# A change to a kernel

A Trainium2 kernel in Tile. Each change is traced through the code before it is run; then its result is given, and at the end why.

## The inputs

From the reference program:

~~~python
D_MODEL = 1024
BATCH = 1
SEQ = 512
DEPTH = 2
N_MIXERS = 3
GLA_HEADS = 4
GLA_DK = D_MODEL // 2 // GLA_HEADS
GLA_DV = D_MODEL // GLA_HEADS
GLA_RANK = 16
GLA_NORMALIZER = 16.0
GLA_CHUNK = 64
GLA_IN = 2 * GLA_HEADS * GLA_DK + 2 * GLA_HEADS * GLA_DV + GLA_RANK
GDN_HEADS = 8
GDN_DK = D_MODEL // GDN_HEADS
GDN_DV = D_MODEL // GDN_HEADS
GDN_CONV = 4
GDN_CHUNK = 64
GDN_CONV_CH = 2 * GDN_HEADS * GDN_DK + GDN_HEADS * GDN_DV
GDN_IN = GDN_CONV_CH + GDN_HEADS * GDN_DV + 2 * GDN_HEADS
SG_WIDTH = D_MODEL
SG_GROUPS = 8
SG_CHUNK = 128
D_FF = ((8 * D_MODEL // 3 + 127) // 128) * 128
FFN_CONV = 3
LN_EPS = 1e-5
RMS_EPS = 1e-6
ALPHA = (2 * DEPTH) ** 0.25
BETA = (8 * DEPTH) ** -0.25
N_GLA_LAYERS = len(range(0, DEPTH, N_MIXERS))
N_GDN_LAYERS = len(range(1, DEPTH, N_MIXERS))
N_SGU_LAYERS = len(range(2, DEPTH, N_MIXERS))
kernel_name = "hybrid_gla_gdn_sgu_convffn_deepnorm"
~~~

The reference program's inputs, by name, type and shape:

~~~text
x: float32 [1, 512, 1024]
gla_w_in: float32 [1, 1024, 3088]
gla_w_gk2: float32 [1, 16, 512]
gla_b_gk: float32 [1, 512]
gla_norm_w: float32 [1, 256]
gla_w_out: float32 [1, 1024, 1024]
gdn_w_in: float32 [1, 1024, 4112]
gdn_conv_w: float32 [1, 4, 3072]
gdn_a_log: float32 [1, 8]
gdn_dt_bias: float32 [1, 8]
gdn_norm_w: float32 [1, 128]
gdn_w_out: float32 [1, 1024, 1024]
sg_w_in: float32 [0, 1024, 2048]
sg_ln_g: float32 [0, 1024]
sg_ln_b: float32 [0, 1024]
sg_w_sp: float32 [0, 8, 128, 128]
sg_b_sp: float32 [0, 8, 128]
sg_w_out: float32 [0, 1024, 1024]
ffn_w_in: float32 [2, 1024, 5632]
ffn_conv_w: float32 [2, 3, 5632]
ffn_w_out: float32 [2, 2816, 1024]
ln_g: float32 [2, 2, 1024]
ln_b: float32 [2, 2, 1024]
~~~

## The kernel

This version passes the check below. Parts that the changes do not touch are left out, as marked.

~~~python
from contextlib import ExitStack
import concourse.bass as bass
import concourse.tile as tile
from concourse import mybir
from concourse.masks import make_identity
from concourse._compat import with_exitstack
F32 = mybir.dt.float32
F32R = mybir.dt.float32r
I32 = mybir.dt.int32
U8 = mybir.dt.uint8
AF = mybir.ActivationFunctionType
ALU = mybir.AluOpType
P = 128
D = 1024
S = 512
NTB = S // P
NC = D // P
DFF = 2816
NF = DFF // P
GH = 4
DH = 8
H0 = 32
ALPHA = 4.0 ** 0.25
LN_EPS = 1e-5
RMS_EPS = 1e-6
GLA_SCALE = 128.0 ** -0.5
GDN_SCALE = 128.0 ** -0.5
NEG = -1.0e30
CHUNKS = ((0, 12), (12, 22))
SLOTS = 53
RAWB = 3
WB = 4
LOOKAHEAD = 2
TAIL = 3
HEADSTART = 3
def c4(t):
    return t.rearrange("p (c i) -> p c i", c=4)
def blk(i, n=P):
    return slice(i * n, i * n + n)
class Trunk:
    def __init__(self, ctx, tc):
        self.tc = tc
        self.nc = nc = tc.nc
        self.n = 0
        ec = ctx.enter_context
        self.cp = ec(tc.tile_pool(name="const", bufs=1))
        self.mp = ec(tc.tile_pool(name="mem", bufs=SLOTS))
        self.wp = ec(tc.tile_pool(name="wts", bufs=WB))
        self.sp = ec(tc.tile_pool(name="small", bufs=4))
        self.pp = ec(tc.tile_pool(name="ps", bufs=8, space=bass.MemoryType.PSUM))
        self.dp = ec(tc.tile_pool(name="scratch", bufs=1, space=bass.MemoryType.DRAM))
        self.ident = self.keep([P, P], "ident")
        make_identity(nc, self.ident)
        self.one = self.keep([P, 1], "one")
        nc.gpsimd.memset(self.one, 1.0)
        self.reset = self.keep([P, S], "reset")
        nc.gpsimd.memset(self.reset, 1.0)
        nc.gpsimd.memset(c4(self.reset)[:, :, 0:1], 0.0)
        self.xh = self.keep([P, NC, S], "xh", F32R)
        self.xl = self.keep([P, NC, S], "xl", F32R)
        self.h = None
        self.plan = []
        self.issued = 0
        self.taken = 0
        self.spent = 0
        self.ready = []
        self.clk = 0.0
        self.tasks = []
        self.flags = {}
    def uid(self, s):
        self.n += 1
        return f"{s}_{self.n}"
    def slot(self, s, dt=F32):
        return self.mp.tile([P, S], dt, name=self.uid(s), tag="slot")
    def psum(self, s):
        return self.pp.tile([P, S], F32, name=self.uid(s), tag="bank")
    def small(self, shape, s, dt=F32, bufs=None):
        return self.sp.tile(shape, dt, name=self.uid(s), tag=s, bufs=bufs)
    def keep(self, shape, s, dt=F32):
        return self.cp.tile(shape, dt, name=self.uid(s), tag=s)
    def spawn(self, gen, delay=0.0):
        self.tasks.append([self.clk + delay, gen])
    def set(self, name, delay=0.0):
        self.flags[name] = self.clk + delay
    def is_set(self, name):
        return name in self.flags and self.flags[name] <= self.clk
    def until(self, name):
        while not self.is_set(name):
            yield 0.4
    def pump(self):
        for t in list(self.tasks):
            if t[0] <= self.clk:
                try:
                    t[0] = self.clk + next(t[1])
                except StopIteration:
                    self.tasks.remove(t)
    def idle(self):
        self.clk = max(self.clk + 0.1, min(t[0] for t in self.tasks))
        self.pump()
    def wait(self, *names):
        while not all(self.is_set(x) for x in names):
            if not self.tasks:
                self.clk += 0.5
            else:
                self.idle()
    def drain(self):
        while self.tasks:
            self.idle()
    def mm(self, out, a, b, start=True, stop=True):
        n = 1
        for d in b.shape[1:]:
            n *= d
        self.clk += n * (0.000424 if b.dtype == F32R else 0.00167)
        self.nc.tensor.matmul(out, a, b, start=start, stop=stop)
    def tr(self, out, a, n=P):
        self.clk += 0.11
        self.nc.tensor.transpose(out, a, self.ident[:n, :n])
    def tr4(self, out, a):
        for j in range(4):
            self.tr(out[:, blk(j)], a[:, blk(j)])
    def mm4(self, out, a, b):
        for j in range(4):
            self.mm(out[:, blk(j)], a[:, blk(j)], b[:, blk(j)])
    def plan_fm(self, w, col):
        self.plan.append(("fm", w, col))
    def plan_tm(self, w, row, n, col):
        self.plan.append(("tm", w, row, n, col))
    def plan_pad(self, pieces):
        self.plan.append(("pad", pieces))
    def plan_out(self, w, row, n):
        for hf in range(2):
            for cp in range((n + 1) // 2):
                self.plan_tm(w, row + 2 * cp * P, min(2, n - 2 * cp), hf * S)
    def issue(self, item):
        nc = self.nc
        raw = self.wp.tile([P, 1024], F32, name=self.uid("raw"), tag="raw", bufs=RAWB)
        wh = self.wp.tile([P, 1024], F32R, name=self.uid("wh"), tag="wh")
        wl = self.wp.tile([P, 1024], F32R, name=self.uid("wl"), tag="wl")
        used = 1024
        if item[0] == "fm":
            _, w, col = item
            nc.sync.dma_start(
                raw.rearrange("p (c f) -> p c f", c=NC),
                w[:, col:col + P].rearrange("(c p) f -> p c f", p=P))
        elif item[0] == "tm":
            _, w, row, n, col = item
            used = n * S
            nc.sync.dma_start(
                raw[:, :used].rearrange("p (j f) -> p j f", j=n),
                w[row:row + n * P, col:col + S].rearrange("(j p) f -> p j f", p=P))
        else:
            nc.gpsimd.memset(raw, 0.0)
            r3 = raw.rearrange("p (c f) -> p c f", c=NC)
            for w, col, n, at in item[1]:
                nc.sync.dma_start(
                    r3[:, :, at:at + n],
                    w[:, col:col + n].rearrange("(c p) f -> p c f", p=P))
        nc.scalar.copy(wh[:, :used], raw[:, :used])
        nc.vector.tensor_sub(wl[:, :used], raw[:, :used], wh[:, :used])
        return wh, wl
    def prefetch(self):
        limit = min(len(self.plan), self.taken + LOOKAHEAD, self.spent + WB)
        while self.issued < limit:
            self.ready.append(self.issue(self.plan[self.issued]))
            self.issued += 1
    def weight(self):
        self.taken += 1
        self.prefetch()
        return self.ready.pop(0)
    def spend(self, n=1):
        self.spent += n
        self.prefetch()
    def fm_mms(self, ps, w, lo, hi):
        wh, wl = (t.rearrange("p (c f) -> p c f", c=NC) for t in w)
        o = ps[:, lo:hi]
        for c in range(NC):
            xh, xl = self.xh[:, c, lo:hi], self.xl[:, c, lo:hi]
            self.mm(o, wh[:, c, :], xh, c == 0, False)
            self.mm(o, wh[:, c, :], xl, False, False)
            self.mm(o, wl[:, c, :], xh, False, c == NC - 1)
            if c % 2:
                self.pump()
    def fm_items(self, items):
        start = 0 if all(self.is_set(("x", tb)) for tb in range(NTB)) else HEADSTART
        first = items[:start]
        ws = [self.weight() for _ in first]
        banks = [self.psum("fm") for _ in first]
        for half in range(2 if first else 0):
            self.wait(("x", 2 * half), ("x", 2 * half + 1))
            for i, f in enumerate(first):
# ... lines 191 to 194 left out
        for f in items[start:]:
# ... lines 196 to 199 left out
            f(ps)
    def tm_terms(self, ps, ah, al, wh, wl, first, last):
        self.mm(ps, ah, wh, first, False)
        self.mm(ps, ah, wl, False, False)
        self.mm(ps, al, wh, False, last)
    def tm_half(self, a, n, tail, done):
        npair = (n + 1) // 2
        ps = [self.psum("tm") for _ in range(NTB)]
        def terms(tb, cp, wh, wl):
            for j in range(min(2, n - 2 * cp)):
                c = 2 * cp + j
                self.tm_terms(ps[tb], *a(c, tb), wh[:, blk(j, S)], wl[:, blk(j, S)], c == 0, c == n - 1)
            self.pump()
        for cp in range(npair - tail):
            w = self.weight()
            for tb in range(NTB):
                terms(tb, cp, *w)
            self.spend()
        ws = [self.weight() for _ in range(tail)]
        for tb in range(NTB):
            for i in range(tail):
                terms(tb, npair - tail + i, *ws[i])
                if tb == NTB - 1:
                    self.spend()
            done(tb, ps[tb])
    def x_tm(self, done):
        a = lambda c, tb: (self.xh[:, c, blk(tb)], self.xl[:, c, blk(tb)])
        self.tm_half(a, NC, 1, done)
    def out_proj(self, a, n, first, final):
        nc = self.nc
        for hf in range(2):
            def done(tb, ps, hf=hf):
                h = self.h[tb][hf]
                if first:
                    nc.vector.scalar_tensor_tensor(h, h, ALPHA, ps, ALU.mult, ALU.add)
                else:
                    nc.vector.tensor_add(h, h, ps)
                if final is not None:
                    if hf == 0:
                        self.st[tb] = self.small([P, 2, 6], "ln_st")
                    nc.vector.bn_stats(self.st[tb][:, hf, :], h)
                    if hf == 1:
                        self.spawn(final(tb))
                        self.pump()
            self.st = self.st if hf else [None] * NTB
            self.tm_half(a, n, TAIL if (hf == 1 and final is not None) else 1, done)
    def split_out(self, dst_h, dst_l, src):
        self.nc.scalar.copy(dst_h, src)
        self.nc.vector.tensor_sub(dst_l, src, dst_h)
    def rsqrt(self, y, x, n):
        nc = self.nc
        t = self.small([P, n], f"rs_t{n}", bufs=2)
        yi = y.bitcast(I32)
        nc.vector.tensor_single_scalar(yi, x.bitcast(I32), 1, op=ALU.logical_shift_right)
        nc.vector.tensor_scalar(yi, yi, -1.0, float(0x5F3759DF), op0=ALU.mult, op1=ALU.add)
        nc.vector.tensor_scalar_mul(x, x, -0.5)
        for _ in range(3):
            nc.vector.tensor_mul(t, y, x)
            nc.vector.tensor_mul(t, t, y)
            nc.vector.scalar_tensor_tensor(y, t, 1.5, y, ALU.add, ALU.mult)
    def columns(self, pieces, s):
        nc = self.nc
        total = sum(n for _, n in pieces)
        out = self.keep([P, total], s)
        at = 0
        for rows, n in pieces:
            r = self.slot("rows")
            nc.gpsimd.dma_start(r[:n, :P], rows)
            ps = self.psum("cols")
            self.tr(ps[:, :n], r[:n, :P], n)
            nc.vector.tensor_copy(out[:, at:at + n], ps[:, :n])
            at += n
        return out
    def load_x(self, x):
        self.h = [[None, None] for _ in range(NTB)]
        for tb in range(NTB):
            for hf in range(2):
                t = self.slot("h")
                self.nc.scalar.dma_start(t, x[blk(tb), blk(hf, S)])
                self.h[tb][hf] = t
        for tb in range(NTB):
            for hf in range(2):
                ps = self.psum("xT")
                self.tr4(ps, self.h[tb][hf])
                xs = (slice(None), slice(4 * hf, 4 * hf + 4), blk(tb))
                self.split_out(self.xh[xs], self.xl[xs], c4(ps))
            self.set(("x", tb))
    def ln_begin(self, li, g, b):
        self.li = li
        self.gb = []
        for src in (g, b):
            for hf in range(2):
                t = self.slot("gb")
                self.nc.gpsimd.dma_start(t, src[blk(hf, S)].partition_broadcast(P))
                self.gb.append(t)
        for tb in range(NTB):
            self.flags.pop(("x", tb), None)
    def ln_stats(self, tb):
        nc = self.nc
        mv = self.small([P, 2], "ln_mv")
        nc.vector.bn_aggr(mv, self.st[tb])
        var = self.small([P, 1], "ln_var")
        nc.vector.tensor_scalar_add(var, mv[:, 1:2], LN_EPS)
        rs = self.small([P, 1], "ln_rs")
        self.rsqrt(rs, var, 1)
        return mv, rs
    def ln(self, tb, spill=False):
        nc = self.nc
        gb, li, h = self.gb, self.li, self.h[tb]
        mv, rs = self.ln_stats(tb)
        nb = self.small([P, 1], "ln_nb")
        nc.vector.scalar_tensor_tensor(nb, mv[:, 0:1], -1.0, rs, ALU.mult, ALU.mult)
        nc.scalar.activation(h[0], h[0], AF.Identity, bias=nb, scale=rs)
        nc.vector.tensor_scalar(h[1], h[1], mv[:, 0:1], rs, op0=ALU.subtract, op1=ALU.mult)
        yield 3.6
        for hf in range(2):
            ps = self.psum("xT")
            self.tr4(ps, h[hf])
            xf = self.slot("xf")
            for j in range(4):
                c = li * NC + 4 * hf + j
                nc.scalar.activation(xf[:, blk(j)], ps[:, blk(j)], AF.Identity,
                                     bias=self.lb[:, c:c + 1], scale=self.lg[:, c:c + 1])
            xs = (slice(None), slice(4 * hf, 4 * hf + 4), blk(tb))
            nc.vector.tensor_copy(self.xh[xs], c4(xf))
            nc.vector.tensor_sub(self.xl[xs], c4(xf), self.xh[xs])
            yield 1.5
        self.set(("x", tb), 1.5)
        yield 12.0
        for hf in range(2):
            nc.vector.tensor_mul(h[hf], h[hf], gb[hf])
            nc.vector.tensor_add(h[hf], h[hf], gb[2 + hf])
            if spill:
                nc.gpsimd.dma_start(self.hd[blk(tb), blk(hf, S)], h[hf])
            yield 5.0
        if spill:
            self.h[tb] = None
    def ln_out(self, tb, out):
        nc = self.nc
        gb, h = self.gb, self.h[tb]
        mv, rs = self.ln_stats(tb)
        for hf in range(2):
            nc.vector.scalar_tensor_tensor(h[hf], h[hf], mv[:, 0:1], gb[hf], ALU.subtract, ALU.mult)
            nc.vector.scalar_tensor_tensor(h[hf], h[hf], rs, gb[2 + hf], ALU.mult, ALU.add)
            nc.sync.dma_start(out[blk(tb), blk(hf, S)], h[hf])
        yield 0.0
    def unspill(self):
        self.h = [[None, None] for _ in range(NTB)]
        for hf in range(2):
            for tb in range(NTB):
                t = self.slot("h")
                self.nc.gpsimd.dma_start(t, self.hd[blk(tb), blk(hf, S)])
                self.h[tb][hf] = t
    def ffn_plan(self, w_in, w_out):
        for f0, f1 in CHUNKS:
            for f in range(f0, f1):
                self.plan_fm(w_in, f * P)
                self.plan_fm(w_in, DFF + f * P)
            self.plan_out(w_out, f0 * P, f1 - f0)
    def ffn_conv(self, ps, cw, b):
        nc = self.nc
        a = self.slot("conv")
        tap = lambda k: cw[:, k * 2 * NF + b:k * 2 * NF + b + 1]
        nc.scalar.activation(a, ps, AF.Identity, scale=tap(2))
        for d in (1, 2):
            nc.vector.scalar_tensor_tensor(a[:, d:], ps[:, :S - d], tap(2 - d), a[:, d:], ALU.mult, ALU.add)
        return a
    def ffn(self, cw, li, g, b, final):
        nc = self.nc
        for ci, (f0, f1) in enumerate(CHUNKS):
            gs, act, items = [], {}, []
            for f in range(f0, f1):
                def gate(ps, f=f):
                    a = self.ffn_conv(ps, cw, f)
                    nc.scalar.activation(a, a, AF.Gelu)
                    act[f] = a
                def up(ps, f=f):
                    u = self.ffn_conv(ps, cw, NF + f)
                    nc.vector.tensor_mul(u, u, act.pop(f))
                    t = self.slot("gh", F32R), self.slot("gl", F32R)
                    self.split_out(*t, u)
                    gs.append(t)
                items += [gate, up]
            self.fm_items(items)
            last = ci == len(CHUNKS) - 1
            if last:
                self.drain()
                self.ln_begin(li, g, b)
            a = lambda c, tb: (gs[c][0][:, blk(tb)], gs[c][1][:, blk(tb)])
            self.out_proj(a, f1 - f0, ci == 0, final if last else None)
    def split_y(self, y, tb, hf, src):
        ps = self.psum("yT")
        self.tr4(ps, src)
        y[tb][hf] = t = self.slot("yh", F32R), self.slot("yl", F32R)
        self.split_out(*t, ps)
    def gates(self, nw, width, sg):
        nc = self.nc
        r = S // width
        for hf in range(2):
            def done(tb, ps, hf=hf):
                t = self.slot("sg")
                nc.scalar.activation(t, ps, AF.Silu)
                t3 = t.rearrange("p (r d) -> p r d", r=r)
                nc.vector.tensor_mul(t3, t3, nw.unsqueeze(1).to_broadcast([P, r, width]))
                sg[tb][hf] = t
                self.set(("sg", tb, hf), 2.0)
            self.x_tm(done)
    def gla_plan(self, w_in, w_out):
        self.plan_pad([(w_in, 3072, 16, 0)])
        for hd in range(GH):
            self.plan_fm(w_in, hd * P)
            self.plan_fm(w_in, 512 + hd * P)
        for base in (1024, 2048):
            for hf in range(2):
                for cp in range(NC // 2):
                    self.plan_tm(w_in, 2 * cp * P, 2, base + hf * S)
        self.plan_out(w_out, 0, NC)
    def gla_consts(self, w_gk2, b_gk, norm_w):
        nc = self.nc
        self.gk2 = self.keep([16, 512], "gk2")
        nc.scalar.dma_start(self.gk2, w_gk2)
        self.gla_nw = self.keep([P, 256], "gla_nw")
        nc.gpsimd.dma_start(self.gla_nw, norm_w.partition_broadcast(P))
        mk = self.slot("maskf")
        nc.gpsimd.memset(mk, 1.0)
        m3 = c4(mk)
        nc.gpsimd.affine_select(m3, m3, pattern=[[0, 4], [1, P]], compare_op=ALU.is_ge, fill=0.0,
                                base=0, channel_multiplier=-1)
        nc.gpsimd.memset(m3[0:64, :, 64:128], 0.0)
        self.gla_mask = self.keep([P, S], "gla_mask", U8)
        nc.gpsimd.tensor_copy(self.gla_mask, mk)
        self.b_gk = self.columns([(b_gk.rearrange("(n p) -> n p", p=P), 4)], "gla_b")
    def gla(self, li, g, b):
        nc = self.nc
        self.flags = {f: t for f, t in self.flags.items() if f[0] == "x"}
        q, k, prep = [None] * GH, [None] * GH, [None] * GH
        lr = self.slot("lr")
        sct = []
        for i in range(2):
            t = self.slot("sc")
            nc.gpsimd.memset(t, 0.0)
            sct.append(t)
        def lr_done(ps):
            nc.scalar.copy(lr[:16, :], ps[:16, :])
            for hd in range(GH):
                self.spawn(prepare(hd), 1.5 + 6.0 * hd)
        def qk_done(ps, hd, which):
            t = self.slot("qk")
            if which == 0:
                nc.scalar.mul(t, ps, GLA_SCALE)
                q[hd] = t
            else:
                nc.scalar.copy(t, ps)
                k[hd] = t
                self.set(("qk", hd), 1.0)
        def prepare(hd):
            ps = self.psum("z")
            self.mm(ps, self.gk2[:, blk(hd)], lr[:16, :])
            z, na = self.slot("z"), self.slot("na")
            nc.scalar.activation(z, ps, AF.Identity, bias=self.b_gk[:, hd:hd + 1])
            nc.vector.scalar_tensor_tensor(na, z, -1.0, z, ALU.mult, ALU.min)
            nc.scalar.activation(na, na, AF.Exp)
            nc.scalar.activation(na, na, AF.Ln, bias=self.one)
            yield 2.0
            nc.vector.scalar_tensor_tensor(z, z, 0.0, na, ALU.min, ALU.subtract)
            bc = self.slot("bc")
            nc.vector.tensor_tensor_scan(bc, self.reset, z, 0.0, ALU.mult, ALU.add)
            b8 = bc.rearrange("p (c i) -> p c i", c=8)
            b4 = c4(bc)
            sc = 1.0 / 16.0
            e2 = self.slot("e2")
            nc.vector.tensor_sub(e2.rearrange("p (c i) -> p c i", c=8), b8,
                                 b8[:, :, 32:33].to_broadcast([P, 8, 64]))
            e1 = self.slot("e1")
            nc.scalar.activation(e1, e2, AF.Exp, scale=sc)
            nc.scalar.activation(e2, e2, AF.Exp, scale=-sc)
            yield 2.0
            e4 = self.slot("e4")
            nc.vector.tensor_sub(c4(e4), b4[:, :, 127:128].to_broadcast([P, 4, P]), b4)
            nc.scalar.activation(e4, e4, AF.Exp, scale=sc)
            e5 = self.slot("e5")
            e54 = c4(e5)
            be = b4[:, :, 63:64].to_broadcast([P, 4, 64])
            nc.vector.tensor_sub(e54[:, :, 0:64], be, b4[:, :, 0:64])
            nc.vector.tensor_sub(e54[:, :, 64:128], b4[:, :, 64:128], be)
            nc.scalar.activation(e5, e5, AF.Exp, scale=sc)
            nc.scalar.activation(bc, bc, AF.Exp, scale=sc)
            dec = self.small([P, 4], "dec")
            yield from self.until(("qk", hd))
            nc.vector.tensor_copy(dec, b4[:, :, 127])
            nc.vector.tensor_mul(e1, e1, q[hd])
            nc.vector.tensor_mul(e2, e2, k[hd])
            yield 2.0
            nc.vector.tensor_mul(e4, e4, k[hd])
            nc.vector.tensor_mul(e54[:, :, 0:64], e54[:, :, 0:64], c4(k[hd])[:, :, 0:64])
            nc.vector.tensor_mul(e54[:, :, 64:128], e54[:, :, 64:128], c4(q[hd])[:, :, 64:128])
            yield 2.0
            nc.vector.tensor_mul(bc, bc, q[hd])
            prep[hd] = (e1, e2, bc, e4, e5, dec)
            q[hd] = k[hd] = None
            self.set(("prep", hd), 2.0)
        items = [lr_done]
        for hd in range(GH):
# ... lines 503 to 559 left out
        def finish(tb, hf):
            yield from self.until(("sg", tb, hf))
            for hd in (2 * hf, 2 * hf + 1):
                yield from self.until(("core", hd))
            t = sg[tb][hf]
            for hd in (2 * hf, 2 * hf + 1):
                w = blk(hd % 2, 256)
                nc.vector.scalar_tensor_tensor(t[:, w], o[hd][tb // 2][:, blk(tb % 2, 256)], rr[:, hd, tb:tb + 1],
                                               t[:, w], ALU.mult, ALU.mult)
            yield 1.0
            self.split_y(y, tb, hf, t)
            self.set(("y", tb, hf), 1.5)
        for hd in range(GH):
            self.spawn(core(hd))
        for hf in range(2):
            def v_done(tb, ps, hf=hf):
                v[tb][hf] = t = self.slot("v")
                nc.scalar.copy(t, ps)
                self.set(("v", tb, hf), 1.0)
            self.x_tm(v_done)
        for hf in range(2):
            for tb in range(NTB):
                self.spawn(finish(tb, hf))
        self.gates(self.gla_nw, 256, sg)
        self.mixer_out(y, li, g, b)
    def mixer_out(self, y, li, g, b, final=None):
        self.ln_begin(li, g, b)
        def a(c, tb):
            hf = c // 4
            self.wait(("y", tb, hf))
            return tuple(t[:, blk(c % 4)] for t in y[tb][hf])
        self.out_proj(a, NC, True, self.ln)
    def gdn_plan(self, w_in, w_out):
        self.plan_pad([(w_in, 4096, 8, 0), (w_in, 4104, 8, H0)])
        for hd in range(DH):
            for base in (0, 1024):
                self.plan_fm(w_in, base + hd * P)
        for hd in range(DH):
            self.plan_fm(w_in, 2048 + hd * P)
        for hf in range(2):
            for cp in range(NC // 2):
                self.plan_tm(w_in, 2 * cp * P, 2, 3072 + hf * S)
        self.plan_out(w_out, 0, NC)
    def gdn_consts(self, conv_w, a_log, dt_bias, norm_w):
        nc = self.nc
        self.gdn_cw = self.columns([(conv_w.rearrange("k (b p) -> (k b) p", p=P), 96)], "gdn_cw")
        self.gdn_nw = self.keep([P, P], "gdn_nw")
        nc.gpsimd.dma_start(self.gdn_nw, norm_w.partition_broadcast(P))
        self.gdn_al = self.keep([P, 2], "gdn_al")
        nc.gpsimd.dma_start(self.gdn_al[H0:H0 + 8, 0:1], a_log.unsqueeze(1))
        nc.gpsimd.dma_start(self.gdn_al[H0:H0 + 8, 1:2], dt_bias.unsqueeze(1))
        self.gdn_neg = self.keep([P, P], "gdn_neg")
        nc.gpsimd.memset(self.gdn_neg, 0.0)
        nc.gpsimd.affine_select(self.gdn_neg, self.gdn_neg, pattern=[[1, P]], compare_op=ALU.is_ge, fill=NEG,
                                base=0, channel_multiplier=-1)
    def gdn_conv(self, ps, b):
        nc = self.nc
        a = self.slot("conv")
        tap = lambda k: self.gdn_cw[:, k * 24 + b:k * 24 + b + 1]
        nc.scalar.activation(a, ps, AF.Identity, scale=tap(3))
        for d in (1, 2, 3):
            nc.vector.scalar_tensor_tensor(a[:, d:], ps[:, :S - d], tap(3 - d), a[:, d:], ALU.mult, ALU.add)
        nc.scalar.activation(a, a, AF.Silu)
        return a
    def gdn(self, li, g, b):
        nc = self.nc
        self.flags = {f: t for f, t in self.flags.items() if f[0] == "x"}
        hs = slice(H0, H0 + 8)
        al = self.gdn_al
        keep = lambda s: self.keep([P, DH, 4], s)
        last, eb, neb, ebl, cd = (keep(s) for s in ("gd_last", "gd_eb", "gd_neb", "gd_ebl", "gd_cd"))
        bn, bp, rk = keep("gd_bn"), keep("gd_bp"), keep("gd_rk")
        ssq, rr = self.keep([P, 2, DH, 4], "gd_ssq"), self.keep([P, DH, 4], "gd_rr")
        bt = self.keep([P, 4, 64], "gd_bt")
        beta = lambda hd: bt[:, :, hd]
        bcol = lambda hd, ck: bt[:, ck, H0 + hd:H0 + hd + 1]
        q, k, v, am, rm, pj = ([None] * DH for _ in range(6))
        ba = self.slot("ba")
        onehot = [self.slot("onehot") for _ in range(2)]
        for i in range(2):
            t = c4(onehot[i])
            nc.gpsimd.memset(onehot[i], 1.0)
            for sgn in (1, -1):
                nc.gpsimd.affine_select(t, t, pattern=[[-sgn, 4], [0, P]], compare_op=ALU.is_ge, fill=0.0,
                                        base=-sgn * (H0 + 4 * i), channel_multiplier=sgn)
        nc.gpsimd.memset(ba[:64, :], 0.0)
        vz = [self.slot("vz") for _ in range(2)]
        for t in vz:
            nc.gpsimd.memset(t, 0.0)
        def ba_done(ps):
            nc.scalar.activation(ba[:8, :], ps[:8, :], AF.Exp, scale=-1.0)
            z, na = self.slot("z"), self.slot("na")
            nc.scalar.activation(z[hs, :], ps[hs, :], AF.Identity, bias=al[hs, 1:2])
            nc.vector.scalar_tensor_tensor(na[hs, :], z[hs, :], -1.0, z[hs, :], ALU.mult, ALU.min)
            nc.scalar.activation(na[hs, :], na[hs, :], AF.Exp)
            nc.scalar.activation(na[hs, :], na[hs, :], AF.Ln, bias=self.one[hs, :])
            nc.vector.scalar_tensor_tensor(z[hs, :], z[hs, :], 0.0, na[hs, :], ALU.max, ALU.add)
            ea = self.keep([P, 1], "gd_ea")
            nc.scalar.activation(ea[hs, :], al[hs, 0:1], AF.Exp)
            nc.vector.tensor_scalar(z[hs, :], z[hs, :], ea[hs, :], -1.0, op0=ALU.mult, op1=ALU.mult)
            nc.vector.tensor_tensor_scan(ba[hs, :], self.reset[hs, :], z[hs, :], 0.0, ALU.mult, ALU.add)
            self.spawn(decays(), 7.0)
        def decays():
            ps = self.psum("bat")
            for ck in range(4):
                self.tr(ps[:, blk(ck, 64)], ba[:64, blk(ck)], 64)
            nc.vector.tensor_copy(bt, ps[:, :256].rearrange("p (c i) -> p c i", c=4))
            nc.vector.tensor_scalar_add(bt[:, :, :8], bt[:, :, :8], 1.0)
            nc.vector.reciprocal(bt[:, :, :8], bt[:, :, :8])
            yield 1.0
            for hd in range(DH):
                ps = self.psum("brow")
                self.mm(ps, onehot[hd // 4][hs, blk(hd % 4)], ba[hs, :])
                pj[hd] = dt = self.slot("dt")
                for ck in range(4):
                    nc.vector.scalar_tensor_tensor(dt[:, blk(ck)], ps[:, blk(ck)], bcol(hd, ck), self.gdn_neg,
                                                   ALU.subtract, ALU.min)
                nc.scalar.copy(last[:, hd, :], c4(ps)[:, :, 127])
                nc.scalar.activation(dt, dt, AF.Exp)
                self.set(("dt", hd), 1.5)
                yield 1.0
            bh = bt[:, :, H0:H0 + 8].rearrange("p c h -> p h c")
            nc.scalar.activation(eb, bh, AF.Exp)
            nc.vector.tensor_scalar_mul(neb, eb, -1.0)
            nc.vector.tensor_sub(ebl, last, bh)
            nc.scalar.activation(ebl, ebl, AF.Exp)
            nc.scalar.activation(cd, last, AF.Exp)
            self.set("decays", 1.0)
        def qk_done(ps, hd, which):
            (q, k)[which][hd] = t = self.gdn_conv(ps, which * 8 + hd)
            self.spawn(qk_task(t, hd, which), 4.5)
        def qk_task(t, hd, which):
            pt = self.psum("qkT")
            self.tr4(pt, t)
            for ck in range(4):
                nc.scalar.activation(pt[:, blk(ck)], pt[:, blk(ck)], AF.Square,
                                     accum_out=ssq[:, which, hd, ck:ck + 1])
            if which == 0:
                return
            yield from self.until(("dt", hd))
            nc.vector.tensor_scalar_add(bp[:, hd, :], ssq[:, 1, hd, :], RMS_EPS)
            nc.vector.reciprocal(bp[:, hd, :], bp[:, hd, :])
            nc.vector.tensor_mul(bp[:, hd, :], bp[:, hd, :], beta(hd))
            nc.vector.tensor_scalar_mul(bn[:, hd, :], bp[:, hd, :], -1.0)
            yield 0.5
            pg = self.psum("pg")
            self.mm4(pg, t, t)
            am[hd] = a = self.slot("am")
            for ck in range(4):
                nc.vector.scalar_tensor_tensor(a[:, blk(ck)], pg[:, blk(ck)], bn[:, hd, ck:ck + 1],
                                               pj[hd][:, blk(ck)], ALU.mult, ALU.mult)
            yield 0.5
            pq = self.psum("pq")
# ... lines 713 to 719 left out
        tt = self.mp.tile([P, 2 * S], F32, name=self.uid("tt"), tag="tt", bufs=1)
        m2 = self.mp.tile([P, 2 * S], F32, name=self.uid("m2"), tag="m2", bufs=1)
        t3 = tt.rearrange("p (i c) -> p i c", i=32)
        m3 = m2.rearrange("p (j i) -> p j i", j=32)
        nc.gpsimd.memset(tt, 0.0)
        nc.gpsimd.memset(tt[:, 0:1024:33], 1.0)
        def base(hg):
            for hd in range(4 * hg, 4 * hg + 4):
# ... lines 728 to 731 left out
            tmp = self.mp.tile([P, 256], F32, name=self.uid("tmp"), tag="tmp", bufs=1)
            for j in range(31):
                n, m = 31 - j, j + 1
                tv = tmp[pr, :n * m].rearrange("p (i c) -> p i c", i=n)
                nc.vector.tensor_tensor(tv, m3[pr, j, j + 1:].unsqueeze(2).to_broadcast([64, n, m]),
                                        t3[pr, j, :m].unsqueeze(1).to_broadcast([64, n, m]), ALU.mult)
                nc.vector.tensor_add(t3[pr, j + 1:, :m], t3[pr, j + 1:, :m], tv)
                if j % 2:
# ... lines 740 to 742 left out
            nc.sync.dma_start(self.dinv[pr].rearrange("u c i -> u (c i)"), m2[pr])
            for hd in range(4 * hg, 4 * hg + 4):
                rm[hd] = r = self.slot("rm")
                nc.gpsimd.memset(r, 0.0)
                for qq in range(4):
                    rw = blk(qq, 32)
                    u = hg * 64 + qq * 16 + (hd % 4) * 4
                    (nc.sync, nc.gpsimd)[qq % 2].dma_start(
                        c4(r)[rw, :, rw], self.dinv[u:u + 4].rearrange("c j i -> j c i"))
                self.spawn(inverse(hd), 6.0)
        def inverse(hd):
            r = rm[hd]
            for lev in range(2):
                if hd > 0:
                    yield from self.until(("lev", lev, hd - 1))
                pt = self.psum("Tt")
                self.tr4(pt, r)
                t = self.slot("T")
                nc.scalar.copy(t, pt)
                yield 1.5
                pv = self.psum("V")
                self.mm4(pv, am[hd], t)
                w = 32 << lev
                blocks = [(o, o + w) for o in range(0, P, 2 * w)]
                for o, m in blocks:
                    nc.scalar.copy(c4(vz[lev])[m:m + w, :, o:o + w], c4(pv)[m:m + w, :, o:o + w])
                yield 1.2
                pr = self.psum("R")
                self.mm4(pr, vz[lev], r)
                self.set(("lev", lev, hd))
                for o, m in blocks:
                    nc.vector.tensor_copy(c4(r)[o:o + w, :, m:m + w], c4(pr)[o:o + w, :, m:m + w])
                yield 1.2
            am[hd] = None
            self.set(("rm", hd))
        def v_done(ps, hd):
            if hd == 0:
                x = self.small([P, 64], "gd_x")
                rs = self.small([P, 64], "gd_rs")
                nc.vector.tensor_scalar_add(x, ssq.rearrange("p a h c -> p (a h c)"), RMS_EPS)
                nc.vector.tensor_copy(rk, x[:, 32:].rearrange("p (h c) -> p h c", h=DH))
                self.rsqrt(rs, x, 64)
                nc.vector.tensor_copy(rr, rs[:, :32].rearrange("p (h c) -> p h c", h=DH))
                nc.vector.tensor_mul(rk, rk, rs[:, 32:].rearrange("p (h c) -> p h c", h=DH))
            t = self.gdn_conv(ps, 16 + hd)
            self.spawn(v_task(t, hd), 4.5)
        def v_task(t, hd):
            pt = self.psum("vT")
            self.tr4(pt, t)
            v[hd] = vt = self.slot("v")
            for ck in range(4):
                nc.scalar.mul(vt[:, blk(ck)], pt[:, blk(ck)], rk[:, hd, ck:ck + 1])
            self.set(("v", hd), 1.0)
            yield 0.0
        items = [ba_done]
        for hd in range(DH):
            for which in range(2):
                items.append(lambda ps, hd=hd, which=which: qk_done(ps, hd, which))
        for hd in range(DH):
# ... lines 802 to 862 left out
        def finish(tb, hf):
            yield from self.until(("sg", tb, hf))
            yield from self.until(("r2", 3 if (hf or tb > 1) else tb))
            t = sg[tb][hf]
            for hd in range(4 * hf, 4 * hf + 4):
                w = blk(hd % 4)
                nc.vector.scalar_tensor_tensor(t[:, w], v[hd][:, blk(tb)], r2[:, hd, tb:tb + 1], t[:, w],
                                               ALU.mult, ALU.mult)
            yield 1.2
            self.split_y(y, tb, hf, t)
            self.set(("y", tb, hf), 1.5)
        for hd in range(DH):
            self.spawn(chain(hd))
        for hf in range(2):
# ... lines 877 to 883 left out
def kernel_body(
# ... lines 885 to 892 left out
    gdn_w_in: bass.AP,
    gdn_conv_w: bass.AP,
    gdn_a_log: bass.AP,
    gdn_dt_bias: bass.AP,
    gdn_norm_w: bass.AP,
    gdn_w_out: bass.AP,
    ffn_w_in: bass.AP,
    ffn_conv_w: bass.AP,
    ffn_w_out: bass.AP,
    ln_g: bass.AP,
    ln_b: bass.AP,
    out: bass.AP,
):
    t = Trunk(ctx, tc)
    ffn_cols = lambda i: ffn_conv_w[i].rearrange("k (b p) -> (k b) p", p=P)
    t.gla_plan(gla_w_in[0], gla_w_out[0])
    t.ffn_plan(ffn_w_in[0], ffn_w_out[0])
    t.gdn_plan(gdn_w_in[0], gdn_w_out[0])
    t.ffn_plan(ffn_w_in[1], ffn_w_out[1])
    t.hd = t.dp.tile([S, D], F32, name="hd", tag="hd")
    t.dblk = t.dp.tile([P, 32, 32], F32, name="dblk", tag="dblk")
    t.dinv = t.dp.tile([P, 32, 32], F32, name="dinv", tag="dinv")
    t.load_x(x[0])
    t.prefetch()
    t.gla_consts(gla_w_gk2[0], gla_b_gk[0], gla_norm_w[0])
    t.lg = t.columns([(ln_g.rearrange("i j (c p) -> (i j c) p", p=P), 4 * NC)], "ln_g")
    t.lb = t.columns([(ln_b.rearrange("i j (c p) -> (i j c) p", p=P), 4 * NC)], "ln_b")
    t.gla(0, ln_g[0, 0], ln_b[0, 0])
    cw = t.columns([(ffn_cols(0)[:88], 88), (ffn_cols(0)[88:], 44)], "ffn_cw")
    t.gdn_consts(gdn_conv_w[0], gdn_a_log[0], gdn_dt_bias[0], gdn_norm_w[0])
    t.ffn(cw, 1, ln_g[0, 1], ln_b[0, 1], lambda tb: t.ln(tb, True))
    t.gdn(2, ln_g[1, 0], ln_b[1, 0])
    cw = t.columns([(ffn_cols(1)[:88], 88), (ffn_cols(1)[88:], 44)], "ffn_cw")
    t.ffn(cw, 3, ln_g[1, 1], ln_b[1, 1], lambda tb: t.ln_out(tb, out[0]))
    t.drain()
_INS = ['x', 'gla_w_in', 'gla_w_gk2', 'gla_b_gk', 'gla_norm_w', 'gla_w_out', 'gdn_w_in', 'gdn_conv_w', 'gdn_a_log',
        'gdn_dt_bias', 'gdn_norm_w', 'gdn_w_out', 'ffn_w_in', 'ffn_conv_w', 'ffn_w_out', 'ln_g', 'ln_b']
_OUTS = [((1, 512, 1024), 'float32')]
def kernel(**inputs):
    import numpy as _np
    import concourse.bacc as _bacc
    import concourse.tile as _tile
    from concourse import mybir as _mybir
# ... lines 936 to 938 left out
    for name in _INS:
        a = _np.ascontiguousarray(inputs[name])
        arrays[f"in_{name}_dram"] = a
        args.append(nc.dram_tensor(f"in_{name}_dram", a.shape, _mybir.dt.from_np(a.dtype), kind="ExternalInput").ap())
    for i, (shape, dtype) in enumerate(_OUTS):
        dt = _mybir.dt.from_np(_np.dtype(dtype))
        args.append(nc.dram_tensor(f"out_{i}_dram", shape, dt, kind="ExternalOutput").ap())
    with _tile.TileContext(nc) as tc:
        kernel_body(tc, *args)
    r = _run(nc, [arrays], core_ids=[0])
    got = tuple(r.results[0][f"out_{i}_dram"] for i in range(len(_OUTS)))
    return got[0]
~~~

## The check

Each version is built for the chip and then run in the instruction-level simulator with its race detector on. The run must end, and the outputs must be finite and agree with the reference within bounds. A version can fail by a data race, a semaphore race, a deadlock, NaN or inf, wrong values, a read of memory that it has not written, or a refusal by the build. The simulator fills memory that was never written with NaN and refuses most reads of bytes that still belong to an earlier tile. Tile gives a tile its slot at its first write; tiles of one tag take their slots in the order in which the code first writes them, while other ready work may be reordered; a deadlock over slots is found when the kernel is built.

## Change 1, to the kernel above

~~~diff
--- before.py
+++ after.py
@@ -33,6 +33,10 @@
 LOOKAHEAD = 2
 TAIL = 3
 HEADSTART = 3
+INV_DELAY = 8.0
+XN_ACT = 2
+XF_ACT = 4
+POOL_LO = 0
 def c4(t):
     return t.rearrange("p (c i) -> p c i", c=4)
 def blk(i, n=P):
@@ -60,6 +64,7 @@
         self.xl = self.keep([P, NC, S], "xl", F32R)
         self.h = None
         self.plan = []
+        self.pool_lo = set()
         self.issued = 0
         self.taken = 0
         self.spent = 0
@@ -156,7 +161,10 @@
                     r3[:, :, at:at + n],
                     w[:, col:col + n].rearrange("(c p) f -> p c f", p=P))
         nc.scalar.copy(wh[:, :used], raw[:, :used])
-        nc.vector.tensor_sub(wl[:, :used], raw[:, :used], wh[:, :used])
+        if self.issued in self.pool_lo:
+            nc.gpsimd.tensor_sub(wl[:, :used], raw[:, :used], wh[:, :used])
+        else:
+            nc.vector.tensor_sub(wl[:, :used], raw[:, :used], wh[:, :used])
         return wh, wl
     def prefetch(self):
         limit = min(len(self.plan), self.taken + LOOKAHEAD, self.spent + WB)
@@ -243,6 +251,8 @@
                         self.pump()
             self.st = self.st if hf else [None] * NTB
             self.tm_half(a, n, TAIL if (hf == 1 and final is not None) else 1, done)
+    def exp_ln_table(self):
+        self.tc.keep_in_program_order(self.nc.scalar.preload_act_table_set("natural_log_exp_and_others"))
     def split_out(self, dst_h, dst_l, src):
         self.nc.scalar.copy(dst_h, src)
         self.nc.vector.tensor_sub(dst_l, src, dst_h)
@@ -257,19 +267,19 @@
             nc.vector.tensor_mul(t, y, x)
             nc.vector.tensor_mul(t, t, y)
             nc.vector.scalar_tensor_tensor(y, t, 1.5, y, ALU.add, ALU.mult)
-    def columns(self, pieces, s):
-        nc = self.nc
-        total = sum(n for _, n in pieces)
-        out = self.keep([P, total], s)
-        at = 0
-        for rows, n in pieces:
+    def columns(self, specs):
+        loads = []
+        for rows, n, dst in specs:
             r = self.slot("rows")
-            nc.gpsimd.dma_start(r[:n, :P], rows)
-            ps = self.psum("cols")
-            self.tr(ps[:, :n], r[:n, :P], n)
-            nc.vector.tensor_copy(out[:, at:at + n], ps[:, :n])
-            at += n
-        return out
+            self.nc.gpsimd.dma_start(r[:n, :P], rows)
+            loads.append((r, n, dst))
+        def task():
+            for r, n, dst in loads:
+                ps = self.psum("cols")
+                self.tr(ps[:, :n], r[:n, :P], n)
+                self.nc.vector.tensor_copy(dst, ps[:, :n])
+                yield 1.0
+        return task()
     def load_x(self, x):
         self.h = [[None, None] for _ in range(NTB)]
         for tb in range(NTB):
@@ -284,6 +294,10 @@
                 xs = (slice(None), slice(4 * hf, 4 * hf + 4), blk(tb))
                 self.split_out(self.xh[xs], self.xl[xs], c4(ps))
             self.set(("x", tb))
+    def ln_consts(self, g, b):
+        self.lg, self.lb = self.keep([P, 4 * NC], "lg"), self.keep([P, 4 * NC], "lb")
+        self.spawn(self.columns([(w.rearrange("i j (c p) -> (i j c) p", p=P), 4 * NC, t)
+                                 for w, t in ((g, self.lg), (b, self.lb))]), 40.0)
     def ln_begin(self, li, g, b):
         self.li = li
         self.gb = []
@@ -301,7 +315,15 @@
         var = self.small([P, 1], "ln_var")
         nc.vector.tensor_scalar_add(var, mv[:, 1:2], LN_EPS)
         rs = self.small([P, 1], "ln_rs")
-        self.rsqrt(rs, var, 1)
+        t = self.small([P, 1], "ln_t")
+        ri = rs.bitcast(I32)
+        nc.vector.tensor_single_scalar(ri, var.bitcast(I32), 1, op=ALU.logical_shift_right)
+        nc.vector.tensor_scalar(ri, ri, -1.0, float(0x5F3759DF), op0=ALU.mult, op1=ALU.add)
+        e = nc.vector
+        e.tensor_scalar_mul(var, var, -0.5)
+        for _ in range(3):
+            e.scalar_tensor_tensor(t, rs, var, rs, ALU.mult, ALU.mult)
+            e.scalar_tensor_tensor(rs, t, 1.5, rs, ALU.add, ALU.mult)
         return mv, rs
     def ln(self, tb, spill=False):
         nc = self.nc
@@ -309,8 +331,11 @@
         mv, rs = self.ln_stats(tb)
         nb = self.small([P, 1], "ln_nb")
         nc.vector.scalar_tensor_tensor(nb, mv[:, 0:1], -1.0, rs, ALU.mult, ALU.mult)
-        nc.scalar.activation(h[0], h[0], AF.Identity, bias=nb, scale=rs)
-        nc.vector.tensor_scalar(h[1], h[1], mv[:, 0:1], rs, op0=ALU.subtract, op1=ALU.mult)
+        for hf in range(2):
+            if hf < XN_ACT:
+                nc.scalar.activation(h[hf], h[hf], AF.Identity, bias=nb, scale=rs)
+            else:
+                nc.vector.tensor_scalar(h[hf], h[hf], mv[:, 0:1], rs, op0=ALU.subtract, op1=ALU.mult)
         yield 3.6
         for hf in range(2):
             ps = self.psum("xT")
@@ -318,17 +343,21 @@
             xf = self.slot("xf")
             for j in range(4):
                 c = li * NC + 4 * hf + j
-                nc.scalar.activation(xf[:, blk(j)], ps[:, blk(j)], AF.Identity,
-                                     bias=self.lb[:, c:c + 1], scale=self.lg[:, c:c + 1])
+                if j < XF_ACT:
+                    nc.scalar.activation(xf[:, blk(j)], ps[:, blk(j)], AF.Identity,
+                                         bias=self.lb[:, c:c + 1], scale=self.lg[:, c:c + 1])
+                else:
+                    nc.vector.tensor_scalar(xf[:, blk(j)], ps[:, blk(j)], self.lg[:, c:c + 1], self.lb[:, c:c + 1],
+                                            op0=ALU.mult, op1=ALU.add)
             xs = (slice(None), slice(4 * hf, 4 * hf + 4), blk(tb))
             nc.vector.tensor_copy(self.xh[xs], c4(xf))
             nc.vector.tensor_sub(self.xl[xs], c4(xf), self.xh[xs])
-            yield 1.5
+            yield 1.0
         self.set(("x", tb), 1.5)
         yield 12.0
         for hf in range(2):
-            nc.vector.tensor_mul(h[hf], h[hf], gb[hf])
-            nc.vector.tensor_add(h[hf], h[hf], gb[2 + hf])
+            nc.gpsimd.tensor_mul(h[hf], h[hf], gb[hf])
+            nc.gpsimd.tensor_add(h[hf], h[hf], gb[2 + hf])
             if spill:
                 nc.gpsimd.dma_start(self.hd[blk(tb), blk(hf, S)], h[hf])
             yield 5.0
@@ -351,11 +380,18 @@
                 self.nc.gpsimd.dma_start(t, self.hd[blk(tb), blk(hf, S)])
                 self.h[tb][hf] = t
     def ffn_plan(self, w_in, w_out):
+        self.pool_lo.update(range(len(self.plan), len(self.plan) + POOL_LO))
         for f0, f1 in CHUNKS:
             for f in range(f0, f1):
                 self.plan_fm(w_in, f * P)
                 self.plan_fm(w_in, DFF + f * P)
             self.plan_out(w_out, f0 * P, f1 - f0)
+    def ffn_consts(self, conv_w):
+        cw = self.keep([P, 6 * NF], "ffn_cw" + str(len(self.tasks)))
+        rows = conv_w.rearrange("k (b p) -> (k b) p", p=P)
+        n = 4 * NF
+        self.spawn(self.columns([(rows[:n], n, cw[:, :n]), (rows[n:], 2 * NF, cw[:, n:])]), 40.0)
+        return cw
     def ffn_conv(self, ps, cw, b):
         nc = self.nc
         a = self.slot("conv")
@@ -428,7 +464,8 @@
         nc.gpsimd.memset(m3[0:64, :, 64:128], 0.0)
         self.gla_mask = self.keep([P, S], "gla_mask", U8)
         nc.gpsimd.tensor_copy(self.gla_mask, mk)
-        self.b_gk = self.columns([(b_gk.rearrange("(n p) -> n p", p=P), 4)], "gla_b")
+        self.b_gk = self.keep([P, 4], "gla_b")
+        self.spawn(self.columns([(b_gk.rearrange("(n p) -> n p", p=P), 4, self.b_gk)]), 0.0)
     def gla(self, li, g, b):
         nc = self.nc
         self.flags = {f: t for f, t in self.flags.items() if f[0] == "x"}
@@ -440,6 +477,7 @@
             nc.gpsimd.memset(t, 0.0)
             sct.append(t)
         def lr_done(ps):
+            self.exp_ln_table()
             nc.scalar.copy(lr[:16, :], ps[:16, :])
             for hd in range(GH):
                 self.spawn(prepare(hd), 1.5 + 6.0 * hd)
@@ -590,6 +628,7 @@
             return tuple(t[:, blk(c % 4)] for t in y[tb][hf])
         self.out_proj(a, NC, True, self.ln)
     def gdn_plan(self, w_in, w_out):
+        self.pool_lo.update(range(len(self.plan), len(self.plan) + POOL_LO))
         self.plan_pad([(w_in, 4096, 8, 0), (w_in, 4104, 8, H0)])
         for hd in range(DH):
             for base in (0, 1024):
@@ -602,7 +641,8 @@
         self.plan_out(w_out, 0, NC)
     def gdn_consts(self, conv_w, a_log, dt_bias, norm_w):
         nc = self.nc
-        self.gdn_cw = self.columns([(conv_w.rearrange("k (b p) -> (k b) p", p=P), 96)], "gdn_cw")
+        self.gdn_cw = self.keep([P, 96], "gdn_cw")
+        self.spawn(self.columns([(conv_w.rearrange("k (b p) -> (k b) p", p=P), 96, self.gdn_cw)]), 40.0)
         self.gdn_nw = self.keep([P, P], "gdn_nw")
         nc.gpsimd.dma_start(self.gdn_nw, norm_w.partition_broadcast(P))
         self.gdn_al = self.keep([P, 2], "gdn_al")
@@ -647,6 +687,7 @@
         for t in vz:
             nc.gpsimd.memset(t, 0.0)
         def ba_done(ps):
+            self.exp_ln_table()
             nc.scalar.activation(ba[:8, :], ps[:8, :], AF.Exp, scale=-1.0)
             z, na = self.slot("z"), self.slot("na")
             nc.scalar.activation(z[hs, :], ps[hs, :], AF.Identity, bias=al[hs, 1:2])
@@ -675,9 +716,11 @@
                     nc.vector.scalar_tensor_tensor(dt[:, blk(ck)], ps[:, blk(ck)], bcol(hd, ck), self.gdn_neg,
                                                    ALU.subtract, ALU.min)
                 nc.scalar.copy(last[:, hd, :], c4(ps)[:, :, 127])
-                nc.scalar.activation(dt, dt, AF.Exp)
-                self.set(("dt", hd), 1.5)
                 yield 1.0
+            yield 1.5
+            for hd in range(DH):
+                nc.scalar.activation(pj[hd], pj[hd], AF.Exp)
+                self.set(("dt", hd), 0.5 * hd + 1.0)
             bh = bt[:, :, H0:H0 + 8].rearrange("p c h -> p h c")
             nc.scalar.activation(eb, bh, AF.Exp)
             nc.vector.tensor_scalar_mul(neb, eb, -1.0)
@@ -749,7 +792,7 @@
                     u = hg * 64 + qq * 16 + (hd % 4) * 4
                     (nc.sync, nc.gpsimd)[qq % 2].dma_start(
                         c4(r)[rw, :, rw], self.dinv[u:u + 4].rearrange("c j i -> j c i"))
-                self.spawn(inverse(hd), 6.0)
+                self.spawn(inverse(hd), INV_DELAY + hd % 4)
         def inverse(hd):
             r = rm[hd]
             for lev in range(2):
@@ -904,7 +947,6 @@
     out: bass.AP,
 ):
     t = Trunk(ctx, tc)
-    ffn_cols = lambda i: ffn_conv_w[i].rearrange("k (b p) -> (k b) p", p=P)
     t.gla_plan(gla_w_in[0], gla_w_out[0])
     t.ffn_plan(ffn_w_in[0], ffn_w_out[0])
     t.gdn_plan(gdn_w_in[0], gdn_w_out[0])
@@ -915,15 +957,13 @@
     t.load_x(x[0])
     t.prefetch()
     t.gla_consts(gla_w_gk2[0], gla_b_gk[0], gla_norm_w[0])
-    t.lg = t.columns([(ln_g.rearrange("i j (c p) -> (i j c) p", p=P), 4 * NC)], "ln_g")
-    t.lb = t.columns([(ln_b.rearrange("i j (c p) -> (i j c) p", p=P), 4 * NC)], "ln_b")
+    t.ln_consts(ln_g, ln_b)
+    cw = [t.ffn_consts(ffn_conv_w[i]) for i in range(2)]
+    t.gdn_consts(gdn_conv_w[0], gdn_a_log[0], gdn_dt_bias[0], gdn_norm_w[0])
     t.gla(0, ln_g[0, 0], ln_b[0, 0])
-    cw = t.columns([(ffn_cols(0)[:88], 88), (ffn_cols(0)[88:], 44)], "ffn_cw")
-    t.gdn_consts(gdn_conv_w[0], gdn_a_log[0], gdn_dt_bias[0], gdn_norm_w[0])
-    t.ffn(cw, 1, ln_g[0, 1], ln_b[0, 1], lambda tb: t.ln(tb, True))
+    t.ffn(cw[0], 1, ln_g[0, 1], ln_b[0, 1], lambda tb: t.ln(tb, True))
     t.gdn(2, ln_g[1, 0], ln_b[1, 0])
-    cw = t.columns([(ffn_cols(1)[:88], 88), (ffn_cols(1)[88:], 44)], "ffn_cw")
-    t.ffn(cw, 3, ln_g[1, 1], ln_b[1, 1], lambda tb: t.ln_out(tb, out[0]))
+    t.ffn(cw[1], 3, ln_g[1, 1], ln_b[1, 1], lambda tb: t.ln_out(tb, out[0]))
     t.drain()
 _INS = ['x', 'gla_w_in', 'gla_w_gk2', 'gla_b_gk', 'gla_norm_w', 'gla_w_out', 'gdn_w_in', 'gdn_conv_w', 'gdn_a_log',
         'gdn_dt_bias', 'gdn_norm_w', 'gdn_w_out', 'ffn_w_in', 'ffn_conv_w', 'ffn_w_out', 'ln_g', 'ln_b']
~~~

### Trace

1. Hunks in diff order.
 - Constants: `INV_DELAY = 8.0`, `XN_ACT = 2`, `XF_ACT = 4`, `POOL_LO = 0`.
 - `issue`: a Pool branch for `wl`, chosen by `self.pool_lo`.
 - `exp_ln_table`: a ScalarE table preload, called in `lr_done` and `ba_done`.
 - `columns`: DMAs at once into "slot" tiles; transpose and copy move to a task, tag "bank".
 - `ln_consts`, `ffn_consts`, `gla_consts`, `gdn_consts`: keep tiles filled by tasks; two `ffn_cw` tiles instead of one tag.
 - `ln_stats`: inline rsqrt, new small tag "ln_t".
 - `ln`: both halves normalised on ScalarE, gamma and beta on Pool, yield 1.0.
 - `decays`: the eight `Exp` on `dt` move behind the loop.
 - `inverse` delay: 8 to 11 instead of 6.
 - `tile_hybrid_trunk_kernel`: all constants are set up before `gla`.

2. Pool branch. `range(len(self.plan), len(self.plan) + POOL_LO)` with 0 is empty, so `pool_lo` stays empty and `self.issued in self.pool_lo` is always false. The VectorE subtraction is unchanged.

3. Table preload. The Trainium skill's "ScalarE: Activation LUTs" lists `natural_log_exp_and_others` as holding exp and ln, with cheap functions in every set. It warns that a function missing from the active set gives wrong results without a fault, and that normally a load is placed before each activation needing one. Is a later Silu or Gelu left on the wrong set? Nothing printed disables those normal loads. The exact behaviour of `keep_in_program_order` and `preload_act_table_set` is not printed; this remains a small unknown.

4. Deferred `b_gk`. Is it read before it is written? `self.spawn(self.columns([...]), 0.0)` appends the task before `gla` begins. `prepare`, the reader, is spawned only in `lr_done`, with at least 1.5 delay. `fm_mms` pumps at c = 1, 3, 5, 7 of the first item, before `f(ps)` can call `lr_done`. The task is due at once, so transpose and copy into `self.b_gk` are traced at the first pump. The read `bias=self.b_gk[:, hd:hd + 1]` follows; closed.

5. Deferred `lg`, `lb`, `ffn_cw`, `gdn_cw`. `load_x` adds 32 transposes at 0.11, so clk is about 3.5 and these tasks fall due near 43.5. One feature-major item costs 24 × 512 × 0.000424 = 5.2. One pad item and eight q/k items bring clk to about 50. The V, gate and output passes follow, before the first `ln` reads `self.lb`. `ffn` reads `cw[0]` and `gdn_conv` reads `gdn_cw` later still. A two-piece task yields 1.0 between pieces, so it ends near 45. All bytes have a writer traced before their reader.

6. Shapes and names. lg: 4 × 8 = 32 rows from 2 × 2 × 8. FFN: 6 × 22 = 132 columns, split as 88 into `cw[:, :88]` and 44 into `cw[:, 88:]`; both are at most 128 rows. Tap index k·44 + b reaches 2·44 + 43 = 131. GDN: 4 × 24 = 96. Do the two `ffn_cw` tiles collide under bufs=1? `len(self.tasks)` is 2 at the first call (`b_gk`, one task for lg and lb) and 3 at the second, since `load_x` and `prefetch` spawn nothing. The tags are `ffn_cw2` and `ffn_cw3`, distinct.

7. Slots. The early `rows` DMAs hold 1 + 2 + 4 + 1 = 8 slots. Do they starve GLA? Just before 43.5: h 8, rows 7, sc 2, prepared heads 0 and 1 hold 10, head 2 at most 5 + 2, head 3 about 5 + 2 + 1. That is about 42 of 53. The readers of `rows` are traced near 43.5, before the V and sg slots of the later passes, so the release does not depend on later slot requests. `core` is partly left out, but it is spawned after the items. No cycle is seen.

8. PSUM. A column task takes one bank, and its reader follows in the same trip. During the items, one bank is open per item (`start` is 0, as `load_x` set all x flags). Eight banks suffice.

9. Space. Const, printed: xh and xl 32768; ident 512; one 4; reset 2048; gk2 2048; gla_nw 1024; mask 512; gla_b 16; lg and lb 256; one ffn_cw 528; gdn_cw 384; gdn_nw 512; al 8; neg 512; eight gd tiles 1024; ssq 256; rr 128; bt 1024; ea 4. Sum 43568. Memory pool: 53 × 2048 + 8192 + 1024 = 117760. Weights: 11 × 4096 = 45056. Small pool: about 2.9 KB. Total about 209300 before the change, against about 208 KiB. The change adds 528 for the second `ffn_cw` and a few dozen bytes for "ln_t", while the n = 1 `rs_t1` tag goes away. That leaves about 3 KB for the left-out tiles and padding; a full close is impossible, but the growth is small.

10. `ln_stats`. With var = -x/2, t = (rs·var)·rs = -x·y²/2, then rs = (t + 1.5)·rs. That is the same Newton step as `rsqrt`, three times. `var` is a [P, 1] per-partition scalar and all operands are fp32 SBUF from partition 0, so the quadrant hazard does not arise. `ri` aliases `rs`, and Tile orders its accesses.

11. `ln`. `hf < XN_ACT` holds for both halves: rs·h + nb with nb = -mean·rs, equal to the old form for half 1. `j < XF_ACT` is always true, so the VectorE branch is dead. `nc.gpsimd.tensor_mul` and `tensor_add` touch h and gb, both SBUF, so the ban on Pool in PSUM is kept. The consecutive Pool pair multiplies then adds the same h on the same partitions, so no core reads another core's output; the add, and the spill DMA after it, get their waits from Tile.

12. Can a Pool memset in `gdn` wait for a slot freed only by the later Pool `tensor_add`? At the start of `gdn`, h 8, gb 4, at most 20 gs and a few xf are live, about 36 of 53. Onehot, ba and vz need 5 more. They fit without that release.

13. `decays`. Each `pj[hd]` is fully written by four subtractions before the trailing loop. That loop has no yield, so all eight `Exp` are traced before any `("dt", hd)` flag matures (at 1.0 or later). `qk_task` waits with `self.until(("dt", hd))` before reading `pj[hd]`. It holds no unread bank over that wait, since the `Square` calls precede it. Part of `qk_task` is left out, but the flag gate precedes it. `last` is still complete before `ebl`.

14. `inverse`. Staggering by `hd % 4` keeps order: `("lev", lev, hd - 1)` is set after `self.mm4(pr, vz[lev], r)` of the previous head, so a later copy into `vz[lev]` is traced after that read. Head 4 waits on head 3 alike. Closed.

15. Weighing. No certain fault is found. The riskiest new access is the deferred `b_gk` read in `prepare`, closed by the zero-delay spawn ahead of `lr_done`. Remaining doubt lies in the preload helper and the roughly 3 KB of space left. The forecast is a pass.

Verdict before the run: it passes the check (chance of passing: 82 in 100).

### Result

The version passed the check.

## Why change 1 passed

A near version was refused by the build:

~~~text
ValueError: I-2048: Engine Pool is invalid for TensorScalarPtr instruction. Must be DVE. A scalar_tensor_tensor runs only on the Vector engine (DVE), and the compiler refuses the program. Use nc.vector.scalar_tensor_tensor
  line 192, in fm_items: self.fm_mms(banks[i], ws[i], half * 256, half * 256 + 256)
  line 183, in fm_mms: self.pump()
  line 95, in pump: t[0] = self.clk + next(t[1])
  line 344, in ln: nc.gpsimd.scalar_tensor_tensor(h[hf], h[hf], 1.0, gb[hf], ALU.mult, ALU.mult)
~~~

From that version to this one (the hunks that bear on the fault; 15 others are left out):

~~~diff
--- before.py
+++ after.py
@@ -342,6 +357,6 @@
         yield 12.0
         for hf in range(2):
-            nc.gpsimd.scalar_tensor_tensor(h[hf], h[hf], 1.0, gb[hf], ALU.mult, ALU.mult)
-            nc.gpsimd.scalar_tensor_tensor(h[hf], h[hf], 1.0, gb[2 + hf], ALU.mult, ALU.add)
+            nc.gpsimd.tensor_mul(h[hf], h[hf], gb[hf])
+            nc.gpsimd.tensor_add(h[hf], h[hf], gb[2 + hf])
             if spill:
                 nc.gpsimd.dma_start(self.hd[blk(tb), blk(hf, S)], h[hf])
~~~

The place where this change could most easily break is the gamma and beta step that `ln` moves from VectorE to Pool. It holds because of `nc.gpsimd.tensor_mul(h[hf], h[hf], gb[hf])` and `nc.gpsimd.tensor_add(h[hf], h[hf], gb[2 + hf])`. Both are two-tensor operations, a form the GPSIMD skill page describes as a Pool instruction, and `h` and `gb` are SBUF slots.

The near version wrote the same arithmetic on Pool as `nc.gpsimd.scalar_tensor_tensor(h[hf], h[hf], 1.0, gb[hf], ALU.mult, ALU.mult)`. The build stopped there: "Engine Pool is invalid for TensorScalarPtr instruction. Must be DVE". The deciding rule comes from that message: `scalar_tensor_tensor` runs only on VectorE. Multiplying by 1.0 was redundant, so the two-operand pair loses nothing.

The add reads what the multiply wrote, and Tile adds the wait between them; both start at the same partition, so each Q7 core reads back only its own share.

The deferred constants hold as well. `self.spawn(self.columns([(b_gk.rearrange("(n p) -> n p", p=P), 4, self.b_gk)]), 0.0)` is due before `lr_done` spawns `prepare`, and the 40.0-delayed tasks fall due near 43.5, ahead of the first `ln`.

On a chip. No chip run of this version is shown, and a pass in the simulator leaves that open.

The trace in hindsight. The forecast was right. Step 11 is the one that bears on the near version's fault. It tested the new Pool pair for memory ("so the ban on Pool in PSUM is kept") and for core order, but never whether the instruction form is allowed on Pool, so the deciding reason is only half reached. Step 15 ranked the `b_gk` read as riskiest instead.



Steps 4, 5 and 7 rest partly on left-out lines of `fm_items`; step 13 partly on `qk_task`. Step 8's "Eight banks suffice" is a guess, and step 9 could not form the full total. The pass settles that the preload helper of step 3 builds, and it settles the space and slot doubts of steps 7, 9 and 12 for this build and simulator.

To carry over. When elementwise work moves from VectorE to Pool, check that the instruction form itself is allowed on Pool, besides the operands' memory: here `tensor_mul` and `tensor_add` build, while `scalar_tensor_tensor` is refused.
